# Encoder block: pooled, self and cross attention branches, gated merge, output norm

A Trainium2 kernel in Tile, and a series of changes to it. Each change is traced through the code, then its result is given.

The kernel walks over blocks of 512 tokens, one for the sample input and two for the prompt. For each block it normalizes and transposes rows into `h`, builds keys and values, and runs a window-pooling branch, self attention and cross attention, whose gated results `merge` sums before `out_phase` projects, normalizes and adds the residual. Operands are split into high and low `F32R` parts so that matmuls on the tensor engine keep near-fp32 precision, while the scalar and vector engines evacuate PSUM and, with the gpsimd engine, split, scale and exponentiate. Python generators interleave the code of two phases through `weave` and `take`, using a running matmul cost. All tiles come from tagged pools with a fixed number of slots, and the framework orders reads, writes and slot reuse from the tile accesses.

## The inputs

The reference program's inputs, by name, type and shape:

~~~text
x_prompt: float32 [1, 1024, 1024]
x_sample: float32 [1, 512, 1024]
mem_prompt: float32 [1, 256, 1024]
mem_sample: float32 [1, 256, 1024]
ln_pre: float32 [1024]
ln_post: float32 [1024]
ln_mem: float32 [1024]
w_in: float32 [1024, 6400]
b_merge: float32 [3, 1024]
q_norm: float32 [64]
k_norm: float32 [64]
w_pool: float32 [4, 128, 128]
pool_scale: float32 [512]
w_mem_kv: float32 [1024, 1024]
w_branch: float32 [3, 512, 1024]
w_out: float32 [1024, 1024]
~~~

## The kernel

This version passes the check below.

~~~python
from contextlib import ExitStack
import numpy as np
import concourse.bass as bass
import concourse.tile as tile
from concourse import mybir
from concourse._compat import with_exitstack
from concourse.masks import make_identity
F32 = mybir.dt.float32
F32R = mybir.dt.float32r
AF = mybir.ActivationFunctionType
ALU = mybir.AluOpType
AX = mybir.AxisListType
P = 128
D = 1024
KC = D // P
BLK = 512
TT = BLK // P
NH, NG, HD = 8, 2, 64
NXH, XHD, NMEM = 4, 128, 256
WINDOWS = (2, 4, 8, 16)
EPS = 1e-6
PAD = 8
OFF = dict(pool_in=0, pool_gate=512, q=1024, k=1536, v=1664, attn_gate=1792, xq=2304, x_gate=2816, merge=3328)
TILES = {}
def _name(key):
    TILES[key] = len(TILES)
for _f in ("pool_in", "pool_gate", "attn_gate", "xq", "x_gate"):
    for _c in range(4):
        _name((_f, _c))
for _n in range(3):
    for _c in range(8):
        _name(("merge", _n, _c))
for _c in range(4):
    _name(("q", _c))
for _c in range(2):
    _name(("kv", _c))
for _n in range(3):
    for _c in range(4):
        _name(("branch", _n, _c))
for _h in range(4):
    for _c in range(2):
        _name(("out", _h, _c))
for _c in range(4):
    _name(("mk", _c))
for _c in range(4):
    _name(("mv", _c))
_name(("pool", 0))
for _c in range(4):
    _name(("pool_rows", _c))
@with_exitstack
def encoder_kernel(ctx: ExitStack, tc, wt, xs, ms, cols, rows, rope, edge, ys):
    nc = tc.nc
    v, act, pool, pe = nc.vector, nc.scalar, nc.gpsimd, nc.tensor
    const = ctx.enter_context(tc.tile_pool(name="const", bufs=1))
    sb = ctx.enter_context(tc.tile_pool(name="sb", bufs=1))
    st = ctx.enter_context(tc.tile_pool(name="st", bufs=8))
    ps = ctx.enter_context(tc.tile_pool(name="ps", bufs=1, space=bass.MemoryType.PSUM))
    count = [0]
    cost = [0.0]
    def nm(s):
        count[0] += 1
        return f"{s}_{count[0]}"
    def U(dt=F32):
        return sb.tile([P, D], dt, tag="u", bufs=NU, name=nm("u"))
    def G(dt=F32):
        return sb.tile([P, D], dt, tag="g", bufs=NG_, name=nm("g"))
    def HT():
        return sb.tile([P, BLK], F32R, tag="h", bufs=2 * KC, name=nm("h"))
    def PT(dt=F32R):
        return sb.tile([P, 2048], dt, tag="pt", bufs=NPT, name=nm("pt"))
    def HU(dt=F32):
        return sb.tile([P, BLK + 2 * PAD], dt, tag="hu", bufs=NHU, name=nm("hu"))
    def RAW():
        return sb.tile([P, D], F32, tag="raw", bufs=NRAW, name=nm("raw"))
    def A(dt=F32):
        return ps.tile([P, 1024], dt, tag="A", bufs=2, name=nm("A"))
    def B(dt=F32):
        return ps.tile([P, 512], dt, tag="B", bufs=2, name=nm("B"))
    def C(dt=F32):
        return ps.tile([P, 512], dt, tag="C", bufs=2, name=nm("C"))
    def S(n):
        return st.tile([P, n], F32, tag=f"s{n}", name=nm("s"))
    def run(g):
        for _ in g:
            pass
    def yield_from(g):
        while True:
            try:
                next(g)
            except StopIteration as e:
                return e.value
    def weave(main, fill, share):
        owed = 0.0
        for _ in with_cost(main):
            owed += _ * share
            while owed > 0:
                c = cost[0]
                if next(fill, fill) is fill:
                    owed = -1e30
                    break
                owed -= cost[0] - c
        run(fill)
    def take(g, ns):
        end = cost[0] + ns
        while cost[0] < end and next(g, g) is not g:
            pass
    def with_cost(g):
        c = cost[0]
        for _ in g:
            yield cost[0] - c
            c = cost[0]
        yield cost[0] - c
    def chain(*gs):
        for g in gs:
            yield from g
    def mm(out, l, r, **k):
        cost[0] += out.free_size() / 2.4
        pe.matmul(out, l, r, **k)
    def tr(out, x, i):
        cost[0] += 107 if i is ident else 56
        pe.transpose(out, x, i[:])
    def mm3(out, l, r, first, last):
        mm(out, l[0], r[0], start=first, stop=False)
        mm(out, l[0], r[1], start=False, stop=False)
        mm(out, l[1], r[0], start=False, stop=last)
    colt = const.tile([P, 44], F32, name="colt")
    nc.sync.dma_start(colt[:], cols)
    ident = const.tile([P, P], F32, name="ident")
    make_identity(nc, ident)
    identr = const.tile([P, P], F32R, name="identr")
    v.tensor_copy(identr[:], ident[:])
    mhalf = const.tile([P, 16], F32, name="mhalf")
    v.memset(mhalf[:], -0.5)
    halo = const.tile([P, 4, PAD], F32, name="halo")
    def late_constants():
        ropet = const.tile([P, 2, 8, HD // 2], F32, name="ropet")
        nc.sync.dma_start(ropet[:].rearrange("p s t d -> p (s t d)"), rope)
        gains = const.tile([P, 2, HD], F32, name="gains")
        nc.sync.dma_start(gains[:].rearrange("p i d -> p (i d)"), rows[0:1, D:D + 128].partition_broadcast(P))
        v.tensor_scalar_mul(gains[:, 0], gains[:, 0], HD ** -0.5)
        lnpost = const.tile([P, D], F32, name="lnpost")
        nc.sync.dma_start(lnpost[:], rows[0:1, 0:D].partition_broadcast(P))
        edget = const.tile([P, 64], F32, name="edget")
        nc.sync.dma_start(edget[:], edge)
        return ropet, gains, lnpost, edget
    def lo_of(out, x, hi):
        v.tensor_tensor(out, x, hi.bitcast(F32), op=ALU.subtract)
    def weights(*key):
        raw = RAW()
        nc.sync.dma_start(raw[:], wt[TILES[key]])
        hi = sb.tile([P, D], F32R, tag="whi", bufs=NW, name=nm("whi"))
        lo = sb.tile([P, D], F32R, tag="wlo", bufs=NW, name=nm("wlo"))
        pool.tensor_scalar(hi[:], raw[:], 1.0, 1.0, op0=ALU.mult, op1=ALU.mult)
        lo_of(lo[:], raw[:], hi[:])
        return hi, lo
    def rstd_of(ss, n, scale):
        r = S(n)
        pool.tensor_scalar(r[:], ss, scale, EPS, op0=ALU.mult, op1=ALU.add)
        pool.tensor_tensor(r[:], r[:], mhalf[:, :n], op=ALU.pow)
        return r
    def norm_rows(src, first=False):
        x, xn, ss = U() if first else RAW(), U(), S(1)
        nc.sync.dma_start(x[:], src)
        act.activation(xn[:], x[:], AF.Square, accum_out=ss[:])
        r = rstd_of(ss[:], 1, 1.0 / D)
        v.tensor_scalar_mul(xn[:], x[:], r[:])
        return xn
    def split_T(src, ntok, gcol, outs):
        for k in range(KC):
            tp = C()
            for t in range(ntok // P):
                tr(tp[:, t * P:(t + 1) * P], src[t][:, k * P:(k + 1) * P], ident)
            g = colt[:, gcol + k:gcol + k + 1]
            hi, lo = outs(k)
            act.activation(hi, tp[:, :ntok], AF.Identity, scale=g)
            v.scalar_tensor_tensor(lo, tp[:, :ntok], g, hi.bitcast(F32), op0=ALU.mult, op1=ALU.subtract)
            yield
    def h_phase(src, h, first=False):
        xn = []
        for t in range(TT):
            xn.append(norm_rows(src[t * P:(t + 1) * P, :], first))
            yield
        def outs(k):
            h.append((HT(), HT()))
            return h[k][0][:], h[k][1][:]
        yield from split_T(xn, BLK, 0, outs)
    def chunk(out, w, h, n=slice(None)):
        for k in range(KC):
            s = slice(k * P, (k + 1) * P)
            mm3(out, (w[0][:, s], w[1][:, s]), (h[k][0][:, n], h[k][1][:, n]), k == 0, k == KC - 1)
            if k % 2:
                yield
    def silu(h, field, c, out):
        b = B()
        yield from chunk(b[:], weights(field, c), h)
        act.activation(out, b[:], AF.Sigmoid)
        v.tensor_tensor(out, b[:], out, op=ALU.mult)
    def silus(h, field, outs):
        for c in range(4):
            if c % 2 == 0:
                outs.append(G())
            yield from silu(h, field, c, outs[c // 2][:, (c % 2) * BLK:(c % 2 + 1) * BLK])
    def split_pair(x):
        t = PT()
        tv = t[:].rearrange("p (c s n) -> p c s n", c=2, s=2)
        xv = x.rearrange("p (c n) -> p c n", c=2)
        act.activation(tv[:, :, 0], xv, AF.Copy)
        lo_of(tv[:, :, 1], xv, tv[:, :, 0])
        return [(tv[:, c, 0], tv[:, c, 1]) for c in range(2)]
    def rope_norm(src, nt, nh, i, t0, t, t2):
        n = nt * nh
        shape, hshape = [P, nt, nh, HD], [P, nt, nh, HD // 2]
        t, t2 = [x.rearrange("p (t h d) -> p t h d", t=nt, h=nh) for x in (t, t2)]
        Cs, Sn = [ropet[:, x, t0:t0 + nt].unsqueeze(2).broadcast_to(hshape) for x in range(2)]
        ev, od = slice(0, 32), slice(32, 64)
        ss = S(16)
        ssv = ss[:, :n].rearrange("p (t h) -> p t h", t=nt)
        act.activation(t2, src, AF.Square)
        v.tensor_tensor(t, src, gains[:, i].unsqueeze(1).unsqueeze(1).broadcast_to(shape), op=ALU.mult)
        v.reduce_sum(ssv, t2, axis=AX.X)
        pool.tensor_scalar(ss[:, :n], ss[:, :n], 1.0 / HD, EPS, op0=ALU.mult, op1=ALU.add)
        pool.tensor_tensor(ss[:, :n], ss[:, :n], mhalf[:, :n], op=ALU.pow)
        v.tensor_tensor(t2[:, :, :, ev], t[:, :, :, od], Sn, op=ALU.mult)
        v.tensor_tensor(t2[:, :, :, od], t[:, :, :, ev], Sn, op=ALU.mult)
        for x in (ev, od):
            pool.tensor_tensor(t[:, :, :, x], t[:, :, :, x], Cs, op=ALU.mult)
        v.tensor_tensor(t[:, :, :, ev], t[:, :, :, ev], t2[:, :, :, ev], op=ALU.subtract)
        v.tensor_tensor(t[:, :, :, od], t[:, :, :, od], t2[:, :, :, od], op=ALU.add)
        v.tensor_tensor(t, t, ssv.unsqueeze(3).broadcast_to(shape), op=ALU.mult)
        return t
    def kv_phase(h, b, kt, vt, tail):
        a = A()
        av = a[:].rearrange("p (t n) -> p t n", t=TT)
        for half in range(2):
            w = weights("kv", half)
            for kk in range(4):
                k = half * 4 + kk
                s = slice(kk * 256, kk * 256 + 256)
                for t in range(TT):
                    ts = slice(t * P, (t + 1) * P)
                    mm3(av[:, t], (h[k][0][:, ts], h[k][1][:, ts]), (w[0][:, s], w[1][:, s]),
                        k == 0 and t % 2 == 0, k == KC - 1 and t % 2 == 1)
                yield
        tail.append(kv_tail(av, b, kt, vt))
        next(tail[0])
    def kv_tail(av, b, kt, vt):
        vv = vt[:, b * TT:(b + 1) * TT]
        src = av[:, :, 128:256].rearrange("p t (g d) -> p t g d", g=NG)
        act.activation(vv[:, :, :, 0], src, AF.Copy)
        lo_of(vv[:, :, :, 1], src, vv[:, :, :, 0])
        t = U()
        rot = rope_norm(av[:, :, 0:128].rearrange("p t (g d) -> p t g d", g=NG), TT, NG, 1, b * TT, t[:, :512], t[:, 512:])
        ss = U(F32R), U(F32R)
        dv = [s[:].rearrange("p (t g r d) -> p t g r d", t=TT, g=NG, r=2) for s in ss]
        for i in range(2):
            act.activation(dv[0][:, :, :, i], rot, AF.Copy)
            lo_of(dv[1][:, :, :, i], rot, dv[0][:, :, :, i])
        yield
        for g in range(NG):
            for s in range(2):
                tp = C(F32R)
                for t in range(TT):
                    tr(tp[:, t * P:(t + 1) * P], dv[s][:, t, g].rearrange("p r d -> p (r d)"), identr)
                act.activation(kt[g][s][:, b * BLK:(b + 1) * BLK], tp[:], AF.Copy)
            yield
    def halo_phase(h):
        o = C()
        for kk in range(4):
            w = weights("pool_rows", kk)
            for i in range(2):
                k = kk * 2 + i
                s = slice(i * 512, i * 512 + 512)
                mm3(o[:PAD], (h[k][0][:, :PAD], h[k][1][:, :PAD]), (w[0][:, s], w[1][:, s]), k == 0, k == KC - 1)
            yield
        r = HU()
        act.activation(r[:PAD, :512], o[:PAD], AF.Copy)
        yield
        tp = C()
        for c in range(4):
            pe.transpose(tp[:, c * PAD:(c + 1) * PAD], r[:PAD, c * P:(c + 1) * P], ident[:PAD, :PAD])
        act.activation(halo[:].rearrange("p c n -> p (c n)"), tp[:, :4 * PAD], AF.Copy)
    def pool_phase(h, b, nb, out):
        raw = RAW()
        nc.sync.dma_start(raw[:, :512], wt[TILES[("pool", 0)], :, :512])
        wp = G(F32R)
        w = wp[:].rearrange("p (s n) -> p s n", s=2)
        pool.tensor_scalar(w[:, 0], raw[:, :512], 1.0, 1.0, op0=ALU.mult, op1=ALU.mult)
        lo_of(w[:, 1], raw[:, :512], w[:, 0])
        gates, mixed = [], []
        def project(c):
            gate = gates[c // 2][:, (c % 2) * BLK:(c % 2 + 1) * BLK]
            o = B()
            s = slice(c * P, (c + 1) * P)
            mm3(o[:], (w[:, 0, s], w[:, 1, s]), mixed[c], True, True)
            v.scalar_tensor_tensor(gate, o[:], colt[:, 40 + c:41 + c], gate, op0=ALU.mult, op1=ALU.mult)
            if c % 2:
                out.extend(split_pair(gates[c // 2][:]))
        for c, win in enumerate(WINDOWS):
            ut, t = HU(), HU()
            bt = B()
            yield from chunk(bt[:], weights("pool_in", c), h)
            n = BLK + 2 * PAD
            act.activation(ut[:, PAD:PAD + BLK], bt[:], AF.Copy)
            for edge_, s in ((b == 0, slice(0, PAD)), (b == nb - 1, slice(PAD + BLK, n))):
                if edge_:
                    v.memset(ut[:, s], 0.0)
                else:
                    v.tensor_copy(ut[:, s], halo[:, c])
            if b < nb - 1:
                v.tensor_copy(halo[:, c], ut[:, BLK:BLK + PAD])
            cur, width = ut, 1
            while width < win:
                v.tensor_tensor(t[:, :n - width], cur[:, :n - width], cur[:, width:n], op=ALU.add)
                cur, n, width = t, n - width, width * 2
            lo = PAD - win // 2
            f = edget[:, c * 16:c * 16 + 16]
            left, right = win // 2, win // 2 - 1
            if b == 0:
                v.tensor_tensor(t[:, lo:lo + left], t[:, lo:lo + left], f[:, :left], op=ALU.mult)
            if b == nb - 1 and right:
                e = lo + BLK
                v.tensor_tensor(t[:, e - right:e], t[:, e - right:e], f[:, 8:8 + right], op=ALU.mult)
            mix = t[:, lo:lo + BLK]
            v.scalar_tensor_tensor(mix, mix, 1.0 / win, ut[:, PAD:PAD + BLK], op0=ALU.mult, op1=ALU.subtract)
            if c % 2 == 0:
                gates.append(G())
            yield from silu(h, "pool_gate", c, gates[c // 2][:, (c % 2) * BLK:(c % 2 + 1) * BLK])
            mh, ml = HU(F32R)[:, :BLK], HU(F32R)[:, :BLK]
            act.activation(mh, mix, AF.Copy)
            lo_of(ml, mix, mh)
            mixed.append((mh, ml))
            if c:
                project(c - 1)
            yield
        project(3)
    def mem_phase(src, out, bank):
        xn = [norm_rows(src[t * P:(t + 1) * P, :]) for t in range(2)]
        mt = PT(), PT()
        m = [[t[:, k * 256:(k + 1) * 256] for t in mt] for k in range(KC)]
        yield from split_T(xn, NMEM, 8, lambda k: m[k])
        mk = [sb.tile([P, 1024], F32R, tag="mkv", bufs=4, name=nm("mk")) for _ in range(2)]
        mv = [sb.tile([P, 1024], F32R, tag="mkv", bufs=4, name=nm("mv")) for _ in range(2)]
        for c in range(0, 4, 2):
            bt = bank()
            for i in range(2):
                yield from chunk(bt[:, i * 256:(i + 1) * 256], weights("mk", c + i), m)
            o = slice(c * 256, c * 256 + 512)
            act.activation(mk[0][:, o], bt[:], AF.Copy)
            lo_of(mk[1][:, o], bt[:], mk[0][:, o])
        b = bank(), bank()
        for kk in range(4):
            w = weights("mv", kk)
            for i in range(2):
                k = kk * 2 + i
                for t in range(2):
                    ts = slice(t * P, (t + 1) * P)
                    mm3(b[t][:], (m[k][0][:, ts], m[k][1][:, ts]),
                        (w[0][:, i * 512:(i + 1) * 512], w[1][:, i * 512:(i + 1) * 512]), k == 0, k == KC - 1)
                yield
        for t in range(2):
            o = slice(t * 512, t * 512 + 512)
            act.activation(mv[0][:, o], b[t][:], AF.Copy)
            lo_of(mv[1][:, o], b[t][:], mv[0][:, o])
        out += [mk, mv]
    def q_phase(h):
        aq = A(), A()
        for kk in range(4):
            w = weights("q", kk)
            for i in range(2):
                k = kk * 2 + i
                s = slice(i * 512, i * 512 + 512)
                for t in range(TT):
                    ts = slice(t * P, (t + 1) * P)
                    mm3(aq[t // 2][:, (t % 2) * 512:(t % 2 + 1) * 512], (h[k][0][:, ts], h[k][1][:, ts]), (w[0][:, s], w[1][:, s]), k == 0, k == KC - 1)
                yield
        return aq
    def q_tail(aq, b, qs):
        ds = []
        for i in range(2):
            src = aq[i][:].rearrange("p (t h d) -> p t h d", t=2, h=NH)
            t, t2 = U(), U()
            rot = rope_norm(src, 2, NH, 0, b * TT + 2 * i, t[:], t2[:])
            d = PT()
            dv = d[:].rearrange("p (t h s d) -> p t h s d", t=2, h=NH, s=2)
            act.activation(dv[:, :, :, 0], rot, AF.Copy)
            lo_of(dv[:, :, :, 1], rot, dv[:, :, :, 0])
            ds.append(d)
        yield
        for t in range(TT):
            q = U(F32R)
            for i in range(2):
                tp = C(F32R)
                for hd in range(4):
                    o = (t % 2) * D + (i * 4 + hd) * P
                    tr(tp[:, hd * P:(hd + 1) * P], ds[t // 2][:, o:o + P], identr)
                act.activation(q[:, i * 512:(i + 1) * 512], tp[:], AF.Copy)
            qs.append(q)
            yield
    def attention(qs, kt, vt, L, gates):
        nch = L // P
        units = [(jp, hd, j) for jp in range(TT // 2) for hd in range(NH) for j in range(2)]
        state = {}
        def scores(i):
            jp, hd, j = units[i]
            g = hd // (NH // NG)
            q = qs[jp * 2 + j][:, hd * P:(hd + 1) * P]
            a = A()
            for n in range(L // 512):
                ns = slice(n * 512, n * 512 + 512)
                mm(a[:, ns], q, kt[g][0][:, ns], start=True, stop=False)
                mm(a[:, ns], q, kt[g][1][:, ns], start=False, stop=True)
            mx, sm, rc = S(1), S(1), S(1)
            v.reduce_max(mx[:], a[:, :L], axis=AX.X, negate=True)
            p = U()
            act.activation(p[:, :L], a[:, :L], AF.Exp, bias=mx[:], accum_out=sm[:])
            v.reciprocal(rc[:], sm[:])
            pool.tensor_scalar(p[:, :L], p[:, :L], rc[:], 1.0, op0=ALU.mult, op1=ALU.mult)
            state[i] = p
        def turn(i):
            jp, hd, j = units[i]
            p = state.pop(i)
            if j == 0:
                state["pt", i // 2] = PT(), PT()
            pv = [t[:, :nch * 256].rearrange("p (c j n) -> p c j n", c=nch, j=2) for t in state["pt", i // 2]]
            tp = A()
            for c in range(nch):
                tr(tp[:, c * P:(c + 1) * P], p[:, c * P:(c + 1) * P], ident)
            tv = tp[:, :L].rearrange("p (c n) -> p c n", c=nch)
            act.activation(pv[0][:, :, j], tv, AF.Copy)
            lo_of(pv[1][:, :, j], tv, pv[0][:, :, j])
        def values(i):
            jp, hd, _ = units[i]
            g = hd // (NH // NG)
            pts = state.pop(("pt", i // 2))
            o = C()
            for c in range(nch):
                for s in range(2):
                    mm(o[:, :256], vt[:, c, g].rearrange("p s d -> p (s d)"), pts[s][:, c * 256:(c + 1) * 256],
                       start=(c == 0 and s == 0), stop=(c == nch - 1 and s == 1))
            r = slice((hd % 2) * 64, (hd % 2) * 64 + 64)
            ot = HU()
            act.activation(ot[r, :256], o[64:128, :256], AF.Copy)
            v.tensor_tensor(ot[r, :256], o[0:64, :256], ot[r, :256], op=ALU.add)
            c = hd // 2
            gs = gates[c // 2][r, (c % 2) * BLK + jp * 256:(c % 2) * BLK + jp * 256 + 256]
            pool.tensor_tensor(gs, gs, ot[r, :256], op=ALU.mult)
        n = len(units)
        for i in range(n + 2):
            if i < n:
                scores(i)
                yield
            if 0 <= i - 1 < n:
                turn(i - 1)
                yield
            if i >= 2 and i % 2 == 1:
                values(i - 2)
                yield
    def cross_in(h, xqs, gates):
        yield from silus(h, "x_gate", gates)
        for c in range(NXH):
            bt = B()
            yield from chunk(bt[:], weights("xq", c), h)
            xq = U(F32R)
            qh, ql = xq[:, 0:BLK], xq[:, BLK:2 * BLK]
            act.activation(qh, bt[:], AF.Copy, scale=XHD ** -0.5)
            v.scalar_tensor_tensor(ql, bt[:], XHD ** -0.5, qh.bitcast(F32), op0=ALU.mult, op1=ALU.subtract)
            xqs.append((qh, ql))
    def cross(xqs, gates, mk, mv, out):
        state = {}
        def scores(c):
            qh, ql = xqs[c]
            a = A()
            ms_ = slice(c * NMEM, (c + 1) * NMEM)
            for t in range(TT):
                ts = slice(t * P, (t + 1) * P)
                mm3(a[:, t * 256:(t + 1) * 256], (qh[:, ts], ql[:, ts]), (mk[0][:, ms_], mk[1][:, ms_]), True, True)
            mx, sm, rc = S(4), S(4), S(4)
            v.reduce_max(mx[:], a[:].rearrange("p (t n) -> p t n", t=TT), axis=AX.X, negate=True)
            p = U()
            for t in range(TT):
                ns = slice(t * 256, t * 256 + 256)
                act.activation(p[:, ns], a[:, ns], AF.Exp, bias=mx[:, t:t + 1], accum_out=sm[:, t:t + 1])
            v.reciprocal(rc[:], sm[:])
            for t in range(TT):
                ns = slice(t * 256, t * 256 + 256)
                pool.tensor_scalar(p[:, ns], p[:, ns], rc[:, t:t + 1], 1.0, op0=ALU.mult, op1=ALU.mult)
            state[c] = p
        def turn(c):
            p = state[c]
            tp = A()
            for m in range(2):
                for t in range(TT):
                    tr(tp[:, m * 512 + t * P:m * 512 + (t + 1) * P], p[:, t * 256 + m * P:t * 256 + (m + 1) * P], ident)
            pt = PT()
            act.activation(pt[:, 0:1024], tp[:], AF.Copy)
            lo_of(pt[:, 1024:2048], tp[:], pt[:, 0:1024])
            state[c] = pt
        def values(c):
            pt = state.pop(c)
            o = C()
            for m in range(2):
                s = slice(m * 512 + c * XHD, m * 512 + (c + 1) * XHD)
                mm3(o[:], (mv[0][:, s], mv[1][:, s]), (pt[:, m * 512:(m + 1) * 512], pt[:, 1024 + m * 512:1024 + (m + 1) * 512]), m == 0, m == 1)
            g = gates[c // 2][:, (c % 2) * BLK:(c % 2 + 1) * BLK]
            v.tensor_tensor(g, o[:], g, op=ALU.mult)
            if c % 2:
                out.extend(split_pair(gates[c // 2][:]))
        for i in range(NXH + 2):
            if i < NXH:
                scores(i)
                yield
            if 0 <= i - 1 < NXH:
                turn(i - 1)
                yield
            if i >= 2:
                values(i - 2)
                yield
    def merge(h, n, br, acc, merged):
        for d in range(KC):
            w = weights("branch", n, d // 2) if d % 2 == 0 else w
            lg = B()
            yield from chunk(lg[:], weights("merge", n, d), h)
            sg = HU()[:, :BLK]
            act.activation(sg, lg[:], AF.Sigmoid, bias=colt[:, 16 + n * 8 + d:17 + n * 8 + d])
            pj = B()
            for k in range(4):
                s = slice((d % 2) * 512 + k * P, (d % 2) * 512 + (k + 1) * P)
                mm3(pj[:], (w[0][:, s], w[1][:, s]), br[k], k == 0, k == 3)
            yield
            if d % 2 == 0 and len(acc) < 4:
                acc.append(G())
                fresh = True
            at = acc[d // 2][:, (d % 2) * BLK:(d % 2 + 1) * BLK]
            if n == ORDER[0]:
                v.tensor_tensor(at, pj[:], sg, op=ALU.mult)
            else:
                v.tensor_tensor(sg, pj[:], sg, op=ALU.mult)
                pool.tensor_tensor(at, at, sg, op=ALU.add)
            if n == ORDER[-1] and d % 2:
                x = acc[d // 2][:]
                mh = G(F32R)
                if d % 4 == 1:
                    mlo = PT()
                ml = mlo[:, (d % 4 // 2) * D:(d % 4 // 2 + 1) * D]
                act.activation(mh[:], x, AF.Copy)
                lo_of(ml, x, mh[:])
                for i in range(2):
                    bs = slice(i * BLK, (i + 1) * BLK)
                    merged.append((mh[:, bs], ml[:, bs]))
            yield
    def out_phase(merged, src, dst):
        y = [PT(F32) for _ in range(2)]
        yv = [t[:].rearrange("p (t n) -> p t n", t=2) for t in y]
        ssq = S(16)[:].rearrange("p (t q) -> p t q", t=TT)
        for qt in range(4):
            a = A()
            for c in range(2):
                w = weights("out", qt, c)
                for t in range(TT):
                    ts = slice(t * P, (t + 1) * P)
                    for kk in range(4):
                        k = c * 4 + kk
                        s = slice(kk * 256, kk * 256 + 256)
                        mm3(a[:, t * 256:(t + 1) * 256], (merged[k][0][:, ts], merged[k][1][:, ts]), (w[0][:, s], w[1][:, s]),
                            k == 0 and t % 2 == 0, k == KC - 1 and t % 2 == 1)
                    yield
            av = a[:].rearrange("p (t n) -> p t n", t=TT)
            for i in range(2):
                act.activation(yv[i][:, :, qt * 256:(qt + 1) * 256], av[:, 2 * i:2 * i + 2], AF.Copy)
            for t in range(TT):
                junk = HU()
                act.activation(junk[:, :256], av[:, t], AF.Square, accum_out=ssq[:, t, qt:qt + 1])
        ss = S(4)
        v.reduce_sum(ss[:], ssq, axis=AX.X)
        r = rstd_of(ss[:], TT, 1.0 / D)
        for t in range(TT):
            yt = yv[t // 2][:, t % 2]
            x = U()
            nc.sync.dma_start(x[:], src[t * P:(t + 1) * P, :])
            v.scalar_tensor_tensor(yt, yt, r[:, t:t + 1], lnpost[:], op0=ALU.mult, op1=ALU.mult)
            v.tensor_tensor(x[:], yt, x[:], op=ALU.add)
            nc.sync.dma_start(dst[t * P:(t + 1) * P, :], x[:])
    def block(x, b):
        return x[b * BLK:(b + 1) * BLK, :]
    units = [(g, b) for g in range(len(xs)) for b in range(xs[g].shape[0] // BLK)]
    h = []
    run(h_phase(block(xs[0], xs[0].shape[0] // BLK - 1), h, True))
    ropet, gains, lnpost, edget = late_constants()
    for ui, (g, b) in enumerate(units):
        x, y = xs[g], ys[g]
        L = x.shape[0]
        nb = L // BLK
        if b == 0:
            kt = [[sb.tile([P, 1024], F32R, tag="kt", bufs=4, name=nm("kt")) for _ in range(2)] for _ in range(NG)]
            vt = sb.tile([P, 8, NG, 2, HD], F32R, tag="vt", bufs=1, name=nm("vt"))
            mem = []
            if nb > 1:
                def before():
                    nonlocal h
                    h1, tail = h, []
                    yield from kv_phase(h1, 1, kt, vt, tail)
                    yield from halo_phase(h1)
                    yield from tail[0]
                    h = []
                    yield from h_phase(block(x, 0), h)
                weave(before(), mem_phase(ms[g], mem, B), 1.0)
        gates, qs, br, tail = [], [], [], []
        if b == 0:
            run(kv_phase(h, b, kt, vt, tail))
        gate = silus(h, "attn_gate", gates)
        take(gate, 10000)
        for t in tail:
            run(t)
        run(gate)
        aq = yield_from(q_phase(h))
        tail = q_tail(aq, b, qs)
        next(tail)
        dense = pool_phase(h, b, nb, br)
        for _ in range(TT):
            take(dense, 8000)
            next(tail)
        if nb == 1:
            weave(dense, mem_phase(ms[g], mem, C), 1.0)
        else:
            run(dense)
        acc, merged = [], []
        weave(attention(qs, kt, vt, L, gates), merge(h, 0, br, acc, None), 0.75 * 1024 / L)
        xqs, xg = [], []
        run(cross_in(h, xqs, xg))
        br = split_pair(gates[0][:]) + split_pair(gates[1][:])
        br2 = []
        weave(cross(xqs, xg, *mem, br2), merge(h, 1, br, acc, None), 4.0)
        run(merge(h, 2, br2, acc, merged))
        if ui + 1 < len(units):
            gn, bn = units[ui + 1]
            nbn = xs[gn].shape[0] // BLK
            h = []
            weave(out_phase(merged, block(x, b), block(y, b)), h_phase(block(xs[gn], 1 if nbn > 1 else bn), h), 0.2)
        else:
            run(out_phase(merged, block(x, b), block(y, b)))
ORDER = (0, 1, 2)
NU, NG_, NRAW, NW, NPT, NHU = 7, 6, 3, 3, 5, 6
def _pack(w_in, w_mem_kv, w_branch, w_out, w_pool):
    perm = np.concatenate([np.arange(0, HD, 2), np.arange(1, HD, 2)])
    def heads(off, n):
        return np.concatenate([off + h * HD + perm for h in range(n)])
    def fm(w, off):
        return w[:, off:off + P].reshape(KC, P, P).transpose(1, 0, 2).reshape(P, D)
    def rowsof(w, k0, nk):
        return w[k0 * P:(k0 + nk) * P].reshape(nk, P, -1).transpose(1, 0, 2).reshape(P, -1)
    wt = np.zeros((len(TILES), P, D), np.float32)
    for key, i in TILES.items():
        f = key[0]
        if f in ("pool_in", "pool_gate", "attn_gate", "xq", "x_gate"):
            wt[i] = fm(w_in, OFF[f] + key[1] * P)
        elif f == "merge":
            wt[i] = fm(w_in, OFF[f] + key[1] * D + key[2] * P)
        elif f == "q":
            wt[i] = rowsof(w_in[:, heads(OFF["q"], NH)], key[1] * 2, 2)
        elif f == "kv":
            c = np.concatenate([heads(OFF["k"], NG), np.arange(OFF["v"], OFF["v"] + P)])
            wt[i] = rowsof(w_in[:, c], key[1] * 4, 4)
        elif f == "branch":
            n, dp = key[1], key[2]
            w = w_branch[n][:, dp * 256:(dp + 1) * 256].reshape(4, P, 2, P)
            wt[i] = w.transpose(1, 2, 0, 3).reshape(P, D)
        elif f == "out":
            wt[i] = rowsof(w_out[:, key[1] * 256:(key[1] + 1) * 256], key[2] * 4, 4)
        elif f == "pool_rows":
            wt[i] = rowsof(w_in[:, :512], key[1] * 2, 2)
        elif f == "mk":
            wt[i] = fm(w_mem_kv, key[1] * P)
        elif f == "mv":
            wt[i] = rowsof(w_mem_kv[:, 512:], key[1] * 2, 2)
        elif f == "pool":
            wt[i, :, :512] = w_pool.transpose(1, 0, 2).reshape(P, 512)
    return wt, perm
def kernel(**inputs):
    import concourse.bacc as _bacc
    import concourse.tile as _tile
    from concourse.bass_utils import run_bass_kernel_spmd as _run
    a = {k: np.asarray(x) for k, x in inputs.items()}
    wt, perm = _pack(a["w_in"], a["w_mem_kv"], a["w_branch"], a["w_out"], a["w_pool"])
    cols = np.concatenate([a["ln_pre"].reshape(8, P).T, a["ln_mem"].reshape(8, P).T, a["b_merge"].reshape(24, P).T,
                           a["pool_scale"].reshape(4, P).T], axis=1)
    rows = np.concatenate([a["ln_post"], a["q_norm"][perm], a["k_norm"][perm]])[None]
    f = np.float32
    t = np.arange(1024)
    inv = f(10000.0) ** (-np.arange(0, 32, 2, dtype=f) / f(32))
    ang = np.concatenate([(t // 64).astype(f)[:, None] * inv, (t % 64).astype(f)[:, None] * inv], axis=-1)
    c, s = np.cos(ang), np.sin(ang)
    rope = np.stack([c, s]).reshape(2, 8, P, HD // 2).transpose(2, 0, 1, 3).reshape(P, 512)
    edge = np.ones((4, 2, 8), f)
    for g, w in enumerate(WINDOWS):
        for i in range(w // 2):
            edge[g, 0, i] = f(w) / f(i + w // 2)
        for i in range(w // 2 - 1):
            edge[g, 1, i] = f(w) / f(w - 1 - i)
    edge = np.broadcast_to(edge.reshape(1, 64), (P, 64))
    ins = {"wt": wt, "x_sample": a["x_sample"][0], "x_prompt": a["x_prompt"][0], "mem_sample": a["mem_sample"][0],
           "mem_prompt": a["mem_prompt"][0], "cols": cols, "rows": rows, "rope": rope, "edge": edge}
    ins = {k: np.ascontiguousarray(x) for k, x in ins.items()}
    nc = _bacc.Bacc("TRN2", target_bir_lowering=False, num_devices=1, dynamic_dma_scratch_size=1024)
    h = {k: nc.dram_tensor(k, x.shape, mybir.dt.from_np(x.dtype), kind="ExternalInput").ap() for k, x in ins.items()}
    y = {k: nc.dram_tensor(k, (n, D), F32, kind="ExternalOutput").ap() for k, n in (("y_sample", 512), ("y_prompt", 1024))}
    with _tile.TileContext(nc) as tc:
        encoder_kernel(tc, h["wt"], [h["x_sample"], h["x_prompt"]], [h["mem_sample"], h["mem_prompt"]],
                       h["cols"], h["rows"], h["rope"], h["edge"], [y["y_sample"], y["y_prompt"]])
    r = _run(nc, [ins], core_ids=[0]).results[0]
    return r["y_prompt"][None], r["y_sample"][None]
~~~

## The check

Each version is built for the chip and then run in the instruction-level simulator with its race detector on. The run must end, and the outputs must be finite and agree with the reference within bounds. A version can fail by a data race (a PSUM bank conflict among them), a semaphore race, a deadlock, NaN or inf, wrong values, a read of memory that it has not written, or a refusal by the build. The simulator fills memory that was never written with NaN and refuses most reads of bytes that still belong to an earlier tile. Tile gives a tile its slot at its first write; tiles of one tag take their slots in the order in which the code first writes them, while other ready work may be reordered; a deadlock over slots is found when the kernel is built.

## Change 1, to the kernel above

~~~diff
--- before.py
+++ after.py
@@ -567,19 +567,15 @@
             av = a[:].rearrange("p (t n) -> p t n", t=TT)
             for i in range(2):
                 act.activation(yv[i][:, :, qt * 256:(qt + 1) * 256], av[:, 2 * i:2 * i + 2], AF.Copy)
-            for t in range(TT):
-                junk = HU()
-                act.activation(junk[:, :256], av[:, t], AF.Square, accum_out=ssq[:, t, qt:qt + 1])
-        ss = S(4)
-        v.reduce_sum(ss[:], ssq, axis=AX.X)
-        r = rstd_of(ss[:], TT, 1.0 / D)
         for t in range(TT):
             yt = yv[t // 2][:, t % 2]
-            x = U()
+            x, o, ss = RAW(), U(), S(1)
             nc.sync.dma_start(x[:], src[t * P:(t + 1) * P, :])
-            v.scalar_tensor_tensor(yt, yt, r[:, t:t + 1], lnpost[:], op0=ALU.mult, op1=ALU.mult)
-            v.tensor_tensor(x[:], yt, x[:], op=ALU.add)
-            nc.sync.dma_start(dst[t * P:(t + 1) * P, :], x[:])
+            act.activation(o[:], yt, AF.Square, accum_out=ss[:])
+            r = rstd_of(ss[:], 1, 1.0 / D)
+            v.scalar_tensor_tensor(o[:], yt, r[:], lnpost[:], op0=ALU.mult, op1=ALU.mult)
+            v.tensor_tensor(o[:], o[:], x[:], op=ALU.add)
+            nc.sync.dma_start(dst[t * P:(t + 1) * P, :], o[:])
     def block(x, b):
         return x[b * BLK:(b + 1) * BLK, :]
     units = [(g, b) for g in range(len(xs)) for b in range(xs[g].shape[0] // BLK)]
~~~

The change takes the sum of squares in `out_phase` from the finished `yt` rows, with a statistic per row tile, and builds the result in a `U()` tile `o` while the residual `x` uses `RAW()`. Two things are to be checked: whether the slots of `x` and `o` come free with `h_phase` woven in, and whether nothing depends on the `ssq` tile that is still declared.

Per row tile, `x` takes a `RAW()` slot at its DMA and `o` a `U()` slot at the `AF.Square` pass. `x` ends at the `tensor_tensor` add and `o` at the DMA to `dst`. Before this tail, `out_phase` yields 4 × 2 × 4 = 32 times at 12 × 256 / 2.4 = 1280 each, so `weave` grants `h_phase` 32 × 1280 × 0.2 = 8192. `h_phase` spends 8 × 4 × 107 = 3424 on transposes, so all its `RAW()` and `U()` tiles are written earlier in code. Its four `xn` end at those transposes, which need only `C()` and `HT()` tiles; three of seven `U()` slots are free for `o` even before then. Each row takes two of the eight `s1` slots, for `ss` and `r`; `ss` ends in `rstd_of` and `r` at the scaling line. Every slot comes free.

`ssq = S(16)[:].rearrange("p (t q) -> p t q", t=TT)` is now neither written nor read. A slot is given at the first write, so this tile takes none of tag `s16` from `rope_norm`. `rstd_of` reads the new `ss`, filled by `accum_out` over all 1024 columns, and nothing needs `ssq`.

Verdict: it passes the check.

Result: the version passed the check.

## Change 2, to the kernel above

~~~diff
--- before.py
+++ after.py
@@ -616,8 +616,8 @@
         tail = q_tail(aq, b, qs)
         next(tail)
         dense = pool_phase(h, b, nb, br)
-        for _ in range(TT):
-            take(dense, 8000)
+        for t in range(TT):
+            take(dense, 6000 if t else 13000)
             next(tail)
         if nb == 1:
             weave(dense, mem_phase(ms[g], mem, C), 1.0)
@@ -639,6 +639,7 @@
         else:
             run(out_phase(merged, block(x, b), block(y, b)))
 ORDER = (0, 1, 2)
+LAG = 2
 NU, NG_, NRAW, NW, NPT, NHU = 7, 6, 3, 3, 5, 6
 def _pack(w_in, w_mem_kv, w_branch, w_out, w_pool):
     perm = np.concatenate([np.arange(0, HD, 2), np.arange(1, HD, 2)])
~~~

The change gives `pool_phase` a budget of 13000 before the first resumption of `q_tail` and 6000 before each later one, in place of 8000 each, and defines `LAG = 2`. Two things are to be checked: whether the new interleaving of `pool_phase` and `q_tail` lets every `PT`, `HU`, `G` and PSUM slot come free, and whether the definition of `LAG` leaves `attention`'s schedule sound.

`chunk` yields after six matmuls, 6 × 512 / 2.4 = 1280. `take(dense, 13000)` stops at 14080, with `c` = 0 finished and `c` = 1 in its `pool_in` chunk; the 6000 budgets stop at 20480, 27520 and 34560. The four `next(tail)` calls meet the four yields of the `for t in range(TT)` loop in `q_tail`. `PT` holds two `ds` and, by `project(3)`, two `split_pair` tiles: four of five. For the sample, `mem_phase` adds two `mt` tiles, but after the last read of `ds` in code, so four are still enough. In code order, `HU` peaks at `t`, `mh`, `ml` and the previous `mh`, `ml`, five of six, until `project(c - 1)` reads that pair; `q_tail` takes none. `G` holds two attention gates, `wp` and two pool gates, five of six. `q_tail` transposes into `C()` while `pool_phase` accumulates in `B()`. No tile of one generator waits on an unissued step of the other.

`attention` here reads literals: `range(n + 2)`, `turn(i - 1)`, `values(i - 2)`. With `n` = 32, odd `i` from 3 to 33 gives `values(1)` to `values(31)`, all 16 pairs. `LAG` has no reader, so the schedule is unaffected.

Verdict: it passes the check.

Result: the version passed the check.

## Change 3, on top of change 1

~~~diff
--- before.py
+++ after.py
@@ -528,7 +528,7 @@
                 mm3(pj[:], (w[0][:, s], w[1][:, s]), br[k], k == 0, k == 3)
             yield
             if d % 2 == 0 and len(acc) < 4:
-                acc.append(G())
+                acc.append(U())
                 fresh = True
             at = acc[d // 2][:, (d % 2) * BLK:(d % 2 + 1) * BLK]
             if n == ORDER[0]:
@@ -538,12 +538,9 @@
                 pool.tensor_tensor(at, at, sg, op=ALU.add)
             if n == ORDER[-1] and d % 2:
                 x = acc[d // 2][:]
-                mh = G(F32R)
-                if d % 4 == 1:
-                    mlo = PT()
-                ml = mlo[:, (d % 4 // 2) * D:(d % 4 // 2 + 1) * D]
+                mh, ml = U(F32R), U(F32R)
                 act.activation(mh[:], x, AF.Copy)
-                lo_of(ml, x, mh[:])
+                lo_of(ml[:], x, mh[:])
                 for i in range(2):
                     bs = slice(i * BLK, (i + 1) * BLK)
                     merged.append((mh[:, bs], ml[:, bs]))
@@ -551,22 +548,17 @@
     def out_phase(merged, src, dst):
         y = [PT(F32) for _ in range(2)]
         yv = [t[:].rearrange("p (t n) -> p t n", t=2) for t in y]
-        ssq = S(16)[:].rearrange("p (t q) -> p t q", t=TT)
         for qt in range(4):
+            ws = [weights("out", qt, c) for c in range(2)]
             a = A()
-            for c in range(2):
-                w = weights("out", qt, c)
-                for t in range(TT):
-                    ts = slice(t * P, (t + 1) * P)
-                    for kk in range(4):
-                        k = c * 4 + kk
-                        s = slice(kk * 256, kk * 256 + 256)
-                        mm3(a[:, t * 256:(t + 1) * 256], (merged[k][0][:, ts], merged[k][1][:, ts]), (w[0][:, s], w[1][:, s]),
-                            k == 0 and t % 2 == 0, k == KC - 1 and t % 2 == 1)
-                    yield
-            av = a[:].rearrange("p (t n) -> p t n", t=TT)
-            for i in range(2):
-                act.activation(yv[i][:, :, qt * 256:(qt + 1) * 256], av[:, 2 * i:2 * i + 2], AF.Copy)
+            for t in range(TT):
+                ts = slice(t * P, (t + 1) * P)
+                for k in range(KC):
+                    s = slice((k % 4) * 256, (k % 4) * 256 + 256)
+                    w = ws[k // 4]
+                    mm3(a[:, t * 256:(t + 1) * 256], (merged[k][0][:, ts], merged[k][1][:, ts]), (w[0][:, s], w[1][:, s]), k == 0, k == KC - 1)
+                yield
+                act.activation(yv[t // 2][:, t % 2, qt * 256:(qt + 1) * 256], a[:, t * 256:(t + 1) * 256], AF.Copy)
         for t in range(TT):
             yt = yv[t // 2][:, t % 2]
             x, o, ss = RAW(), U(), S(1)
~~~

The change moves `acc` and the split `merged` halves to `U()` tiles, and makes `out_phase` finish each token tile over all `KC` chunks before copying it out. Two things are to be checked: whether token tiles sharing a bank of `a` keep their sums when each starts at `k == 0`, and whether the `NU` slots cover `acc`, `mh` and `ml` beside `qs`, `p` and `xqs`.

`a` spans two banks, with `t` = 0, 1 in the first and `t` = 2, 3 in the second. The loop now finishes all eight `k` of one `t` before the next `t` starts. A start clears written bits and leaves data, as the Trainium skill's "PSUM — Partial Sum Buffer" states, so the neighbour's finished sum survives until its copy. That place holds.

`NU` is 7. Grant that every `qs`, `p` and `xqs` slot has come back when `merge(h, 2, br2, acc, merged)` runs; four `acc` tiles remain. At `d` = 1, `mh` and `ml` make six, and `acc[0]` is released: five. At `d` = 3 there are seven, then six after `acc[1]`. At `d` = 5, `mh` takes the seventh slot and `ml` finds none.

`acc[2]` is released only after `lo_of(ml[:], x, mh[:])`, which is waiting. `acc[3]` ends at its own split, whose tiles follow this `ml` in tag order. The five `merged` tiles end in `out_phase`, whose first token tile already reads `merged[7]`. The circle is closed. The next `h_phase` queues behind it: three row tiles keep all `RAW()` slots, waiting for `xn`.

Verdict: it deadlocks.

Result: the version deadlocked.

~~~text
DeadlockException: Deadlock detected!
Tile u_725_3727 (needed by I-3729, InstTensorTensor from kernel.py::147) is waiting for a slot of tag 'u' of pool 'sb' (bufs=7); all of that tag's slots are held by u_430_2087, u_510_2392, u_690_3514, u_691_3515, u_707_3620, u_708_3621, u_724_3726.
Tile raw_764_3902 (needed by I-3905, InstDMACopy from kernel.py::163) is waiting for a slot of tag 'raw' of pool 'sb' (bufs=3); all of that tag's slots are held by raw_752_3875, raw_756_3884, raw_760_3893.
If the tiles on a line above must be live at the same time, raise bufs= for their tag or give some of them another tag.
  line 694, in kernel: with _tile.TileContext(nc) as tc:
~~~

## Change 4, on top of change 2

~~~diff
--- before.py
+++ after.py
@@ -123,8 +123,12 @@
         mm(out, l[0], r[0], start=first, stop=False)
         mm(out, l[0], r[1], start=False, stop=False)
         mm(out, l[1], r[0], start=False, stop=last)
+    ordered = [True]
+    def load(out, src):
+        d = nc.sync.dma_start(out, src)
+        if ordered[0]:
+            tc.keep_in_program_order(d)
     colt = const.tile([P, 44], F32, name="colt")
-    nc.sync.dma_start(colt[:], cols)
     ident = const.tile([P, P], F32, name="ident")
     make_identity(nc, ident)
     identr = const.tile([P, P], F32R, name="identr")
@@ -132,22 +136,22 @@
     mhalf = const.tile([P, 16], F32, name="mhalf")
     v.memset(mhalf[:], -0.5)
     halo = const.tile([P, 4, PAD], F32, name="halo")
+    ropet = const.tile([P, 2, 8, HD // 2], F32, name="ropet")
+    gains = const.tile([P, 2, HD], F32, name="gains")
+    lnpost = const.tile([P, D], F32, name="lnpost")
+    edget = const.tile([P, 64], F32, name="edget")
     def late_constants():
-        ropet = const.tile([P, 2, 8, HD // 2], F32, name="ropet")
-        nc.sync.dma_start(ropet[:].rearrange("p s t d -> p (s t d)"), rope)
-        gains = const.tile([P, 2, HD], F32, name="gains")
-        nc.sync.dma_start(gains[:].rearrange("p i d -> p (i d)"), rows[0:1, D:D + 128].partition_broadcast(P))
+        load(ropet[:].rearrange("p s t d -> p (s t d)"), rope)
+        load(gains[:].rearrange("p i d -> p (i d)"), rows[0:1, D:D + 128].partition_broadcast(P))
         v.tensor_scalar_mul(gains[:, 0], gains[:, 0], HD ** -0.5)
-        lnpost = const.tile([P, D], F32, name="lnpost")
-        nc.sync.dma_start(lnpost[:], rows[0:1, 0:D].partition_broadcast(P))
-        edget = const.tile([P, 64], F32, name="edget")
-        nc.sync.dma_start(edget[:], edge)
-        return ropet, gains, lnpost, edget
+        load(lnpost[:], rows[0:1, 0:D].partition_broadcast(P))
+        load(edget[:], edge)
+        ordered[0] = False
     def lo_of(out, x, hi):
         v.tensor_tensor(out, x, hi.bitcast(F32), op=ALU.subtract)
     def weights(*key):
         raw = RAW()
-        nc.sync.dma_start(raw[:], wt[TILES[key]])
+        load(raw[:], wt[TILES[key]])
         hi = sb.tile([P, D], F32R, tag="whi", bufs=NW, name=nm("whi"))
         lo = sb.tile([P, D], F32R, tag="wlo", bufs=NW, name=nm("wlo"))
         pool.tensor_scalar(hi[:], raw[:], 1.0, 1.0, op0=ALU.mult, op1=ALU.mult)
@@ -160,7 +164,7 @@
         return r
     def norm_rows(src, first=False):
         x, xn, ss = U() if first else RAW(), U(), S(1)
-        nc.sync.dma_start(x[:], src)
+        load(x[:], src)
         act.activation(xn[:], x[:], AF.Square, accum_out=ss[:])
         r = rstd_of(ss[:], 1, 1.0 / D)
         v.tensor_scalar_mul(xn[:], x[:], r[:])
@@ -175,11 +179,11 @@
             act.activation(hi, tp[:, :ntok], AF.Identity, scale=g)
             v.scalar_tensor_tensor(lo, tp[:, :ntok], g, hi.bitcast(F32), op0=ALU.mult, op1=ALU.subtract)
             yield
-    def h_phase(src, h, first=False):
-        xn = []
-        for t in range(TT):
-            xn.append(norm_rows(src[t * P:(t + 1) * P, :], first))
-            yield
+    def norms(src, first=False):
+        return [norm_rows(src[t * P:(t + 1) * P, :], first) for t in range(TT)]
+    def h_phase(src, h, xn=None):
+        xn = xn or norms(src)
+        yield
         def outs(k):
             h.append((HT(), HT()))
             return h[k][0][:], h[k][1][:]
@@ -241,6 +245,8 @@
                     mm3(av[:, t], (h[k][0][:, ts], h[k][1][:, ts]), (w[0][:, s], w[1][:, s]),
                         k == 0 and t % 2 == 0, k == KC - 1 and t % 2 == 1)
                 yield
+        if ordered[0]:
+            late_constants()
         tail.append(kv_tail(av, b, kt, vt))
         next(tail[0])
     def kv_tail(av, b, kt, vt):
@@ -281,7 +287,7 @@
         act.activation(halo[:].rearrange("p c n -> p (c n)"), tp[:, :4 * PAD], AF.Copy)
     def pool_phase(h, b, nb, out):
         raw = RAW()
-        nc.sync.dma_start(raw[:, :512], wt[TILES[("pool", 0)], :, :512])
+        load(raw[:, :512], wt[TILES[("pool", 0)], :, :512])
         wp = G(F32R)
         w = wp[:].rearrange("p (s n) -> p s n", s=2)
         pool.tensor_scalar(w[:, 0], raw[:, :512], 1.0, 1.0, op0=ALU.mult, op1=ALU.mult)
@@ -445,15 +451,15 @@
             gs = gates[c // 2][r, (c % 2) * BLK + jp * 256:(c % 2) * BLK + jp * 256 + 256]
             pool.tensor_tensor(gs, gs, ot[r, :256], op=ALU.mult)
         n = len(units)
-        for i in range(n + 2):
+        for i in range(n + 2 * LAG):
             if i < n:
                 scores(i)
                 yield
-            if 0 <= i - 1 < n:
-                turn(i - 1)
-                yield
-            if i >= 2 and i % 2 == 1:
-                values(i - 2)
+            if 0 <= i - LAG < n:
+                turn(i - LAG)
+                yield
+            if i >= 2 * LAG and (i - 2 * LAG) % 2 == 1:
+                values(i - 2 * LAG)
                 yield
     def cross_in(h, xqs, gates):
         yield from silus(h, "x_gate", gates)
@@ -565,8 +571,9 @@
                             k == 0 and t % 2 == 0, k == KC - 1 and t % 2 == 1)
                     yield
             av = a[:].rearrange("p (t n) -> p t n", t=TT)
+            cs = slice(qt * 256, qt * 256 + 256)
             for i in range(2):
-                act.activation(yv[i][:, :, qt * 256:(qt + 1) * 256], av[:, 2 * i:2 * i + 2], AF.Copy)
+                v.tensor_tensor(yv[i][:, :, cs], av[:, 2 * i:2 * i + 2], lnpost[:, cs].unsqueeze(1).broadcast_to([P, 2, 256]), op=ALU.mult)
             for t in range(TT):
                 junk = HU()
                 act.activation(junk[:, :256], av[:, t], AF.Square, accum_out=ssq[:, t, qt:qt + 1])
@@ -576,16 +583,17 @@
         for t in range(TT):
             yt = yv[t // 2][:, t % 2]
             x = U()
-            nc.sync.dma_start(x[:], src[t * P:(t + 1) * P, :])
-            v.scalar_tensor_tensor(yt, yt, r[:, t:t + 1], lnpost[:], op0=ALU.mult, op1=ALU.mult)
-            v.tensor_tensor(x[:], yt, x[:], op=ALU.add)
+            load(x[:], src[t * P:(t + 1) * P, :])
+            v.scalar_tensor_tensor(x[:], yt, r[:, t:t + 1], x[:], op0=ALU.mult, op1=ALU.add)
             nc.sync.dma_start(dst[t * P:(t + 1) * P, :], x[:])
     def block(x, b):
         return x[b * BLK:(b + 1) * BLK, :]
     units = [(g, b) for g in range(len(xs)) for b in range(xs[g].shape[0] // BLK)]
     h = []
-    run(h_phase(block(xs[0], xs[0].shape[0] // BLK - 1), h, True))
-    ropet, gains, lnpost, edget = late_constants()
+    first = block(xs[0], xs[0].shape[0] // BLK - 1)
+    xn = norms(first, True)
+    load(colt[:], cols)
+    run(h_phase(first, h, xn))
     for ui, (g, b) in enumerate(units):
         x, y = xs[g], ys[g]
         L = x.shape[0]
~~~

The change routes loads through `load`, ordered until `late_constants` ends, moves that call into `kv_phase`, spaces `attention`'s stages by `LAG`, and applies `lnpost` while evacuating `a`. Two things are to be checked: whether `colt`, `ropet`, `gains`, `lnpost` and `edget` are loaded before each is read, and whether the `U` and `PT` slots suffice for the units `attention` keeps in flight.

`norms` never reads `colt`; `load(colt[:], cols)` precedes `run(h_phase(first, h, xn))`, where `split_T` first reads it. The first `kv_phase` calls `late_constants` after its matmuls and before `next(tail[0])`, whose `rope_norm` reads `ropet` and `gains`. `edget` and `lnpost` are read later, in `pool_phase` and `out_phase`. The ordered loads are four rows, `colt`, two `kv` tiles and four constants; none needs a slot released by a later load. Every constant is written before its reader. `out_phase` still squares the unscaled `av`, so `r` is unchanged.

With `n` = 32 and `LAG` = 2, `i` reaches 35 and `values(1)` to `values(31)` cover 16 pairs. Before `turn(i - LAG)`, three `p` tiles are live beside four `qs`: seven of `NU` = 7. In `PT`, `br` holds two tiles, the pair awaiting `values` two, and the next pair wants two, six against `NPT` = 5. The sixth waits for the matmuls in `values` of the older pair, which need only written tiles and a `C()` bank, never the waiting one. The slots therefore circulate.

Verdict: it passes the check.

Result: the version passed the check.

## Change 5, on top of change 4

~~~diff
--- before.py
+++ after.py
@@ -451,7 +451,7 @@
             gs = gates[c // 2][r, (c % 2) * BLK + jp * 256:(c % 2) * BLK + jp * 256 + 256]
             pool.tensor_tensor(gs, gs, ot[r, :256], op=ALU.mult)
         n = len(units)
-        for i in range(n + 2 * LAG):
+        for i in range(n + 2):
             if i < n:
                 scores(i)
                 yield
@@ -606,11 +606,12 @@
                 def before():
                     nonlocal h
                     h1, tail = h, []
+                    xn = norms(block(x, 0))
                     yield from kv_phase(h1, 1, kt, vt, tail)
                     yield from halo_phase(h1)
                     yield from tail[0]
                     h = []
-                    yield from h_phase(block(x, 0), h)
+                    yield from h_phase(block(x, 0), h, xn)
                 weave(before(), mem_phase(ms[g], mem, B), 1.0)
         gates, qs, br, tail = [], [], [], []
         if b == 0:
~~~

The change shortens `attention`'s loop from `n + 2 * LAG` to `n + 2` steps and, in `before`, issues `norms` for block 0 ahead of `kv_phase`, passing `xn` to `h_phase`. Two things are to be checked: whether the `U` slots held by `xn` leave enough for `kv_tail` and `mem_phase` to proceed, and whether every pair of `units` reaches `values` before the loop ends.

In `before`, `norms` fills four `U()` tiles that live until the `split_T` of block 0. `mem_phase` adds two `xn`, making six, and releases them after its own `split_T`, which needs only `C()` and `PT()` tiles. `kv_tail` then takes `t` and the two `ss` tiles: 4 + 3 = 7, equal to `NU`. Its transposes release `ss` without another `U()`. Nothing waits in a circle, so this place holds.

`n` is 2 × 8 × 2 = 32, and `range(n + 2)` ends at `i` = 33. `turn(i - LAG)` reaches `turn(31)` at that last step. `values(i - 2 * LAG)` runs for odd `i` from 5 to 33, hence for units 1 to 29: 15 calls for 16 pairs. `values(31)` would need `i` = 35.

Unit 31 is `jp` = 1, `hd` = 7. Its `gs` is `gates[1]`, partitions 64-127, columns 768-1023, and `pool.tensor_tensor(gs, gs, ot[r, :256], op=ALU.mult)` never touches it. `split_pair(gates[1][:])` passes the bare silu gate of 64 features for tokens 256-511 of every block into `merge`, and both outputs come out wrong.

Verdict: it gives wrong values.

Result: the version gave wrong values.

~~~text
output 0 (1, 1024, 1024): relative error 8.507e-02 (under 2e-2 is asked for); farthest at (0, 304, 61): -7.64410400390625 for -16.160615921020508
output 1 (1, 512, 1024): relative error 8.548e-02 (under 2e-2 is asked for); farthest at (0, 433, 97): -34.43949890136719 for -25.272449493408203
~~~
